# A change to a kernel

A Trainium2 kernel in Tile. Each change is traced through the code before it is run; then its result is given, and at the end why.

## The inputs

From the reference program:

~~~python
D_MODEL = 1024
BATCH = 1
SEQ = 512
DEPTH = 1
MLA_HEADS = 8
MLA_Q_LORA = 256
MLA_KV_LORA = 128
MLA_NOPE = 64
MLA_ROPE = 32
MLA_V = 64
MLA_QK = MLA_NOPE + MLA_ROPE
MLA_WIDTH = MLA_HEADS * MLA_V
ROPE_THETA = 10000.0
FOX_HEADS = 8
FOX_HEAD_DIM = 64
FOX_WIDTH = FOX_HEADS * FOX_HEAD_DIM
Q_BLOCK = 128
IN_SPLIT_SIZES = (MLA_Q_LORA, MLA_KV_LORA, MLA_ROPE, FOX_WIDTH, FOX_WIDTH, FOX_WIDTH, FOX_HEADS, D_MODEL, D_MODEL)
IN_COLS = MLA_Q_LORA + MLA_KV_LORA + MLA_ROPE + 3 * FOX_WIDTH + FOX_HEADS + 2 * D_MODEL
N_EXPERTS = 64
N_GROUPS = 8
TOPK_GROUPS = 4
TOP_K = 6
D_EXPERT = 256
D_SHARED = 256
ROUTED_SCALE = 2.5
EXPERT_BLOCK = 128
N_MOD = 6
NORM_EPS = 1e-6
NEG_INF = -1e30
HEAD_DIM = 64
H_NSA = 4
H_DIL = 6
H_SB = 6
DIL_PAIRS = ((128, 1), (512, 4), (2048, 16))
N_DIL_GROUPS = len(DIL_PAIRS)
H_PER_DIL = H_DIL // N_DIL_GROUPS
CMP_LEN = 32
CMP_STRIDE = 16
CMP_HIDDEN = 128
SEL_BLOCK = 64
SEL_TOPK = 16
WIN_NSA = 512
D_FF = 4 * D_MODEL
RMS_EPS = 1e-6
def setup_inputs(seed=0):
    out = dict(first_inputs(seed))
    for name, value in second_inputs(seed + 1).items():
        if name != "x":
            out[name + "_2"] = value
    return out
def setup_inputs(seed=0):
    import zlib
    import numpy as np
    out = dict(_drawn_inputs(seed))
    spreads = {}
    factors = {'g_mix_norm': 3.141,
     'g_q_lat': 8.0,
     'g_kv_lat': 6.682,
     'norm_mix_2': 4.624,
     'norm_mlp_2': 3.387,
     'qk_gain_nsa_2': 8.0,
     'qk_gain_dil_2': 8.0,
     'cmp_pe_2': 2.871}
    for name, (base, spread) in spreads.items():
        noise = np.random.default_rng([zlib.crc32(name.encode()), seed]).standard_normal(out[name].shape)
        drawn = base * np.exp(spread * noise) if base else spread * noise
        out[name] = jnp.asarray(drawn.astype(out[name].dtype))
    for name, factor in factors.items():
        out[name] = (out[name] * factor).astype(out[name].dtype)
    return out
~~~

## The kernel

This version passes the check below. Parts that the changes do not touch are left out, as marked.

~~~python
# ... lines 1 to 6 stand in the diff
from concourse import mybir
from concourse.bass import ds
from concourse._compat import with_exitstack
F32 = mybir.dt.float32
F32R = mybir.dt.float32r
BF = mybir.dt.bfloat16
# ... lines 13 to 15 left out
OP = mybir.AluOpType
AX = mybir.AxisListType
T, D, NCH = 512, 1024, 4
KC = D // 128
# ... lines 20 to 44 left out
class Split:
    def __init__(self, hi, lo):
        self.hi, self.lo = hi, lo
class Kern:
    def __init__(self, ctx, tc, I, out):
        self.ctx, self.tc, self.nc, self.I, self.out = ctx, tc, tc.nc, I, out
        self.keep = ctx.enter_context(tc.tile_pool(name="keep", bufs=1))
# ... lines 52 to 55 left out
    def raw(self, n):
        return self.rp.tile([128, self.RAW], F32, name="raw", bufs=self.nraw)[:, :n]
    def hilo(self, n):
        hi = self.wp.tile([128, self.HALF], F32R, name="whi", bufs=self.NHI)[:, :n]
        lo = self.wp.tile([128, self.HALF], F32R, name="wlo", bufs=self.NLO)[:, :n]
        return hi, lo
    def acc(self, name="acc"):
        return self.ps.tile([128, 512], F32, name=name, tag="acc", bufs=4)
    def sps(self, name="s"):
        return self.ps.tile([128, 512], F32, name=name, tag="s", bufs=2)
    def tps(self, name="t"):
        return self.ps.tile([128, 512], F32, name=name, tag="t", bufs=2)
    def split(self, src, hi, lo):
        self.nc.scalar.activation(hi, src, AF.Copy)
        return self.nc.vector.tensor_tensor(lo, src, hi.bitcast(F32), op=OP.subtract)
# ... lines 71 to 73 left out
    def load_w(self, w, c0, n, k0=0, nk=KC):
# ... lines 75 to 77 left out
    def split_w(self, r, after=None):
        _, nk, n = r.shape
        hi, lo = self.hilo(nk * n)
        hi = hi.rearrange("p (k n) -> p k n", n=n)
        lo = lo.rearrange("p (k n) -> p k n", n=n)
# ... lines 83 to 86 left out
    def mm3(self, out, lh, ll, rh, rl, start, stop):
        mm = self.nc.tensor.matmul
        mm(out, lh, rh, start=start, stop=False)
        mm(out, lh, rl, start=False, stop=False)
        mm(out, ll, rh, start=False, stop=stop)
    def stream(self, w, c0, n, nk=KC, k0=0):
        r = self.load_w(w, c0, n, k0, nk)
        h = min(nk, self.HALF // n)
        parts = [self.split_w(r[:, j:j + h]) for j in range(0, nk, h)]
        class B:
            def hi(_, k, s):
                return parts[k // h].hi[:, k % h, s]
            def lo(_, k, s):
                return parts[k // h].lo[:, k % h, s]
        return B()
    def proj(self, out, wb, s, act, nk=KC, ts=slice(None)):
        for k in range(nk):
            self.mm3(out[:, ts], wb.hi(k, s), wb.lo(k, s), act.hi[:, k, ts], act.lo[:, k, ts],
                     start=(k == 0), stop=(k == nk - 1))
    def proj_parts(self, out, wb, s, act):
        for k in range(KC):
            self.mm3(out, wb.hi(k, s), wb.lo(k, s), act.hi[:, k, :], act.lo[:, k, :], start=(k == 0), stop=(k == KC - 1))
            if k % 2 == 2 - 1:
# ... lines 110 to 116 stand in the diff
        with self.tc.tile_pool(name="cs", bufs=1) as tp:
            jp = tp.tile([128, 128], I32, name="jp")
            nc.gpsimd.iota(jp, pattern=[[1, 128]], base=0, channel_multiplier=-1)
            self.ident = keep.tile([128, 128], F32, name="ident")
            nc.vector.tensor_scalar(self.ident, jp[:, :128], 0.0, None, op0=OP.is_equal)
            self.identb = keep.tile([128, 128], BF, name="identb")
            nc.vector.tensor_copy(self.identb, self.ident)
            self.cmask = keep.tile([128, 128], BF, name="cmask")
            nc.vector.tensor_scalar(self.cmask, jp[:, :128], 0.0, NEG, op0=OP.is_gt, op1=OP.mult)
            self.before = keep.tile([128, 128], BF, name="before")
            nc.vector.tensor_scalar(self.before, jp[:, :128], 0.0, None, op0=OP.is_gt)
            self.onesb = keep.tile([128, 128], BF, name="onesb")
            nc.vector.memset(self.onesb, 1.0)
            self.ones = keep.tile([128, 128], F32, name="ones")
            nc.vector.memset(self.ones, 1.0)
        self.eps = keep.tile([128, 1], F32, name="eps")
        nc.vector.memset(self.eps, EPS)
        rows = self.keep.tile([96, 128], F32, name="rows")
        nc.vector.memset(rows, 0.0)
        self.col0 = {}
        at = 0
        for name in ("c", "g_mix_norm", "g_q_lat", "g_kv_lat", "norm_mix_2", "norm_mlp_2"):
            a = I[name].rearrange("o (r p) -> (o r) p", p=128)
# ... lines 140 to 145 stand in the diff
        nc.vector.tensor_copy(self.cols, pc[:, :96])
        self.cond = keep.tile([128, 8], F32, name="cond")
# ... lines 148 to 168 stand in the diff
                    self.mod_last = nc.tensor.matmul(p[32 * g:32 * g + 32], self.condb[:, k, :], r[:, u, g, :],
                                                     start=False, stop=(k == KC - 1))
            yield
        sm = pool.tile([64, 512], F32, name="msm", tag="w2k", bufs=4)
        nc.vector.tensor_copy(sm, p[:64])
        t = self.tps()
# ... lines 175 to 178 left out
        yield mc
    def mod_steps(self, j, acc):
        nc, I = self.nc, self.I
        w = I["w_mod"][0]
        def step(q):
            if q == 0:
                nc.gpsimd.memset(acc, 0.0)
                nc.sync.dma_start(acc[0:1, :], I["b_mod"][:, j * D:(j + 1) * D])
            r = self.load_w(w, j * D, D, 2 * q, 2)
            for u in range(2):
                k = 2 * q + u
                nc.vector.scalar_tensor_tensor(acc, r[:, u, :], self.cond[:, k:k + 1], acc,
# ... lines 191 to 203 left out
        for _ in range(3):
# ... lines 205 to 217 left out
    def softmax_p(self, wk, s_ps, n):
# ... lines 219 to 221 left out
        P = wk.tile([128, 512], F32, name="P", tag="P", bufs=4)
# ... lines 223 to 228 left out
        for kb in range(i + 1):
# ... lines 230 to 234 left out
    def run(g):
        for _ in g:
            pass
    @staticmethod
    def mix(g, *fs):
        f = chain(*fs)
        for _ in g:
            next(f, None)
        Kern.run(f)
    def causal_pair(self, wk, qs, ks, vs, o):
        nc = self.nc
        PTs = []
        for hs in range(2):
            PT = wk.tile([128, 4, 512], F32, name="PT", tag="PT", bufs=2)
            PTs.append(PT)
            for i in range(NCH):
# ... lines 251 to 254 left out
                P, st = self.softmax_p(wk, s, n)
# ... lines 256 to 258 left out
        po = self.acc("po")
        for kb in range(NCH):
# ... lines 261 to 264 left out
    def rope_pos(self, pool):
        self.pos = pool.tile([128, 512], I32, name="ri", tag="w2k", bufs=4)
        self.rowcast(self.pos, self.I["positions"])
    def rope_tables(self, pool):
        nc, pi = self.nc, self.pos
        tab = pool.tile([128, 4, 512], F32, name="rope", tag="o2")
        ang = tab[:, 0, :]
        nc.vector.tensor_copy(ang, pi)
        nc.vector.tensor_scalar(ang, ang, self.cst[:, 0:1], None, op0=OP.mult)
        outs = []
        magic = 12582912.0
        c1 = 6.28125
        rest = 2 * math.pi - c1
        c2 = float(np.float32(np.round(rest * 2 ** 20) / 2 ** 20))
        c3 = float(np.float32(rest - c2))
        for name, off in (("cos", 0.25), ("sin", 0.0)):
            kk = pool.tile([128, 512], F32, name="kk", tag="w2k", bufs=4)
            nc.vector.tensor_scalar(kk, ang, 1.0 / (2 * math.pi), off, op0=OP.mult, op1=OP.add)
            nc.vector.tensor_scalar(kk, kk, magic, None, op0=OP.add)
            nc.vector.tensor_scalar(kk, kk, magic, None, op0=OP.subtract)
            r = tab[:, 1 + len(outs), :]
            nc.vector.scalar_tensor_tensor(r, kk, -c1, ang, op0=OP.mult, op1=OP.add)
            nc.vector.scalar_tensor_tensor(r, kk, -c2, r, op0=OP.mult, op1=OP.add)
            nc.vector.scalar_tensor_tensor(r, kk, -c3, r, op0=OP.mult, op1=OP.add)
            if off:
                nc.vector.tensor_scalar(r, r, math.pi / 2, None, op0=OP.add)
            nc.vector.tensor_scalar(r, r, 3.1415925, -3.1415925, op0=OP.min, op1=OP.max)
            nc.scalar.activation(r, r, AF.Sin)
            outs.append(r)
        cos, sin = outs
        nc.vector.tensor_scalar(sin, sin, self.cst[:, 1:2], None, op0=OP.mult)
        return cos, sin
    def phase_a(self, ffn):
        nc, tc, I = self.nc, self.tc, self.I
        self.modd = tc.dram_tile([4, D], F32, name="modd")
        right = ExitStack()
        self.rp, self.nraw = right.enter_context(tc.tile_pool(name="ar", bufs=1, side="right")), 3
        hp = right.enter_context(tc.tile_pool(name="ah", bufs=1, side="right"))
        hT = Split(hp.tile([128, KC, T], F32R, name="hh", tag="hh"), hp.tile([128, KC, T], F32R, name="hl", tag="hl"))
        att = ExitStack()
        ap = att.enter_context(tc.tile_pool(name="aa", bufs=1, side="right"))
        def unit(name, dt=F32):
# ... lines 307 to 319 stand in the diff
        wr = w.rearrange("(k p) n -> p k n", p=128)
        lraw, lws = [], {}
        def lat_load(h):
            r = ap.tile([128, 4, NL], F32, name="lraw", tag="PT", bufs=2)
            nc.sync.dma_start(r[:, :, 0:416], wr[:, 4 * h:4 * h + 4, 0:416])
            nc.sync.dma_start(r[:, :, 416:424], wr[:, 4 * h:4 * h + 4, 1952:1960])
            lraw.append(r)
# ... lines 327 to 331 left out
        scr = unit("xscr").rearrange("p a n -> p (a n)")
        rs = self.rstd(xs, st, lambda j: scr)
        for i in range(NCH):
            nc.vector.tensor_scalar(xs[i], xs[i], rs[i], None, op0=OP.mult)
        g0 = self.col0["g_mix_norm"]
        def h_cols(half, p):
            for mc in self.mod_first(ap, half, p):
                if mc is None:
                    yield
            scc = ap.tile([128, 4], F32, name="scc", bufs=2)
            nc.vector.scalar_tensor_tensor(scc, mc[:, 1], 1.0, self.cols[:, g0 + 4 * half:g0 + 4 * half + 4], op0=OP.add, op1=OP.mult)
            for j in range(4):
                k = 4 * half + j
                t = self.tps()
                for i in range(NCH):
                    d = nc.tensor.transpose(t[:, i * 128:(i + 1) * 128], xs[i][:, k * 128:(k + 1) * 128], self.ident)
                    self.order(self.mod_last, d)
                f = w2k("hf")
                if j % 2:
                    nc.scalar.activation(f, t, AF.Identity, scale=scc[:, j:j + 1], bias=mc[:, 0, j:j + 1])
                else:
                    nc.vector.tensor_scalar(f, t, scc[:, j:j + 1], mc[:, 0, j:j + 1], op0=OP.mult, op1=OP.add)
                self.split(f, hT.hi[:, k, :], hT.lo[:, k, :])
        ql = ap.tile([128, 4, T], F32R, name="ql", tag="o0")
        kl = ap.tile([128, 4, T], F32R, name="kl", tag="o1")
        qlat = Split(ql[:, 0:2], ql[:, 2:4])
        kvlat = Split(kl[:, 0:1], kl[:, 1:2])
        def latents(half):
            for kk in range(4 * half, 4 * half + 4):
                wb, k = lat_w(kk // 2), kk % 2
                for c in range(NCH):
                    cc = slice(c * 128, (c + 1) * 128)
                    self.mm3(ps[c][:, :NL], hT.hi[:, kk, cc], hT.lo[:, kk, cc], wb.hi[:, k], wb.lo[:, k],
                             kk == 0, kk == KC - 1)
                yield
        self.run(h_cols(0, self.acc()))
# ... lines 368 to 373 stand in the diff
        self.mix(latents(0), q)
        lat_load(1)
        self.run(latents(1))
        fqt, fkt, fvt = [], [], []
        def fox_qk(g, parts=(0, 1), bank=self.acc):
            for tl, base, row in [((fqt, 416, 64), (fkt, 928, 65))[j] for j in parts]:
                wb = self.stream(w, base + g * 256, 256)
                for j in range(2):
                    t = unit("fx")
                    tl.append(t)
                    nc.gpsimd.memset(t[64:66], 1.0)
                    p = bank()
                    yield from self.proj_parts(p, wb, slice(j * 128, (j + 1) * 128), hT)
                    sc = 0.125 if tl is fqt else 1.0
                    nc.scalar.activation(t[0:64, 0, :], p[0:64], AF.Copy, scale=sc)
                    nc.scalar.activation(t[0:64, 1, :], p[64:128], AF.Copy, scale=sc)
                    pr = 2 * g + j
                    yield nc.sync.dma_start(t[row:row + 1, :, :], (Fp if tl is fqt else Fn)[2 * pr:2 * pr + 2, :])
        lts = [unit("lat") for _ in range(2)]
        class Lat:
            def __getitem__(_, i):
# ... lines 395 to 435 left out
        nc.vector.tensor_scalar(cos, cos, msc, None, op0=OP.mult)
        nc.vector.tensor_scalar(sin, sin, msc, None, op0=OP.mult)
# ... lines 438 to 471 left out
        hi, lo = self.hilo(1024)
# ... lines 473 to 479 left out
        for pr in range(4):
# ... lines 481 to 541 left out
        def fox_pair(pr):
            return heads_of(fqt, fkt, fvt, pr, 66, of)
        gt = []
        def gates(b):
            t = unit("gt")
            gt.append(t)
            wb = self.stream(w, 1960 + b * 256, 256)
            for j in range(2):
                p = self.acc()
                yield from self.proj_parts(p, wb, slice(j * 128, (j + 1) * 128), hT)
                nc.scalar.activation(t[:, j, :], p, AF.Tanh, scale=0.5)
        mods = []
        for j in range(2, 6):
            acc = []
            def first(q, j=j, acc=acc):
                if not acc:
                    acc.extend(self.mod_steps(j, ap.tile([128, D], F32, name="macc")))
                acc[q]()
            mods += [lambda q=q, f=first: f(q) for q in range(4)]
        def mod_some(n):
            for _ in range(n):
                mods.pop(0)()
                yield
        mix = self.mix
        mix(mla_pair(0), fox_qk(0, (1,)), mod_some(1))
        mix(mla_pair(1), fox_v(0), mod_some(1))
        mix(mla_pair(2), fox_qk(1), mod_some(2))
        mix(mla_pair(3), fox_v(1), mod_some(1))
# ... lines 570 to 576 stand in the diff
            wf = self.stream(I["w_o_fox"][0], b * 256, 256, nk=4)
            for j in range(2):
                m = b * 2 + j
                s = slice(j * 128, (j + 1) * 128)
                pa, pf = self.acc(), self.acc()
                self.proj(pa, wa, s, om, nk=4)
# ... lines 583 to 585 left out
                nc.vector.scalar_tensor_tensor(f, gt[m // 2][:, m % 2, :], 1.0, pa, op0=OP.add, op1=OP.mult)
                nc.vector.scalar_tensor_tensor(f2, gt[4 + m // 2][:, m % 2, :], 1.0, pf, op0=OP.add, op1=OP.mult)
                nc.vector.tensor_tensor(f, f, f2, op=OP.add)
                nc.scalar.activation(mg.hi[:, m, :], f, AF.Copy, scale=0.5)
                nc.vector.scalar_tensor_tensor(mg.lo[:, m, :], f, 0.5, mg.hi[:, m, :].bitcast(F32),
                                               op0=OP.mult, op1=OP.subtract)
# ... lines 592 to 596 left out
        with tc.tile_pool(name="wo", bufs=1, side="right") as wo:
            mgate = wo.tile([128, D], F32, name="mgate")
# ... lines 599 to 651 left out
    NB = LONE + (E - 3 - ALONE) // 2
# ... lines 653 to 657 left out
    def open_head(self):
        self.early = ExitStack()
# ... lines 660 to 662 left out
        hp = self.hp = self.hd.enter_context(self.tc.tile_pool(name="bh", bufs=1))
        self.nrm = ExitStack()
        self.np = self.nrm.enter_context(self.tc.tile_pool(name="fn", bufs=1, side="right"))
# ... lines 666 to 778 left out
        nc, I = self.nc, self.I
# ... lines 780 to 832 left out
    def expert_h(self, parts, xT, gate, name="hs"):
# ... lines 834 to 838 left out
        hs = ep.tile([128, 256], F32, name=name, bufs=2 if name == "hs" else 1)
# ... lines 840 to 842 left out
    def expert_out(self, parts, hs, y=None):
# ... lines 844 to 875 left out
    def phase_b(self):
        nc, tc, I = self.nc, self.tc, self.I
        xr, hT, hp = self.xres, self.h2T, self.hp
        E, STAT, LONE, NB = self.E, self.STAT, self.LONE, self.NB
# ... lines 880 to 930 left out
        pc = self.sps("cnt")
# ... lines 932 to 961 left out
        P = hp.tile([64, 2, NB], F32, name="P")
# ... lines 963 to 1011 left out
        po = self.sps("over")
# ... lines 1013 to 1019 left out
        po = self.sps("over")
# ... lines 1021 to 1025 left out
        po = self.sps("over")
# ... lines 1027 to 1041 left out
        self.ep = ep = ex.enter_context(tc.tile_pool(name="be", bufs=1))
# ... lines 1043 to 1087 left out
        def overflow():
# ... lines 1089 to 1091 left out
            with tc.If(more > 0):
                with tc.For_i(0, more) as q:
# ... lines 1094 to 1100 left out
                    for b in range(NCH):
                        with tc.If(ne > 128 * b):
# ... lines 1103 to 1105 left out
                            o2 = ep.tile([128, 1], F32, name="o_tokf")
                            o3 = ep.tile([128, 1], F32, name="o_gate")
# ... lines 1108 to 1115 left out
                            hs = self.expert_h(parts, xT, o3, "ho")
# ... lines 1117 to 1165 left out
    def tail(self):
        nc, xr, hT = self.nc, self.xres, self.cT
        gfin, gmix = self.gains
        G = 2
        sq2, xn2 = [self.hold.tile([128, self.RAW], F32, name="rawh", bufs=self.NP) for _ in range(2)]
        for a in range(0, NCH, G):
            self.combine(self.done, range(a, a + G))
            st = self.nst[:, a * 6:(a + G) * 6].rearrange("p (s n) -> p s n", s=6)
            xs = [xr[:, a + j, :] for j in range(G)]
# ... lines 1175 to 1203 left out
    def norm_chunk(self, pool, i, gname, hT, after=None):
# ... lines 1205 to 1222 left out
    def qk_norm(self, pool, p, gcol, dst):
        nc = self.nc
        n = p.shape[-1]
        sq = pool.tile([128, 512], F32, name="qsq", tag="w2k", bufs=3)[:, :n]
        nc.scalar.activation(sq, p, AF.Square)
        tot = self.tps()
        nc.tensor.matmul(tot[:, :n], self.bd, sq, start=True, stop=True)
        r = pool.tile([128, 512], F32, name="qr", tag="w2k", bufs=3)[:, :n]
        nc.scalar.activation(r, tot[:, :n], AF.Ln, bias=self.eps, scale=1.0 / 64)
        nc.scalar.activation(r, r, AF.Exp, scale=-0.5)
        t = pool.tile([128, 512], F32, name="qt", tag="w2k", bufs=3)[:, :n]
        nc.vector.tensor_tensor(t, r, r, op=OP.mult)
        nc.scalar.activation(sq, tot[:, :n], AF.Identity, bias=self.eps, scale=1.0 / 64)
        nc.vector.scalar_tensor_tensor(t, sq, -0.5, t, op0=OP.mult, op1=OP.mult)
        nc.vector.scalar_tensor_tensor(r, t, 1.5, r, op0=OP.add, op1=OP.mult)
        for u in range(2):
            if dst[u] is None:
                continue
            s = slice(u * 64, (u + 1) * 64)
            nc.vector.scalar_tensor_tensor(dst[u], p[s], gcol[u][s], r[s], op0=OP.mult, op1=OP.mult)
# ... lines 1243 to 1251 left out
    def phase_c(self):
        nc, tc, I = self.nc, self.tc, self.I
# ... lines 1254 to 1256 left out
        cat = cx.enter_context(tc.tile_pool(name="cat", bufs=1, side="right")).tile([128, 6, T], F32, name="cat")
# ... lines 1258 to 1263 left out
        def unit(name):
            return ap.tile([128, 2, 512], F32, name=name, tag="u4", bufs=6)
# ... lines 1266 to 1292 left out
        ntri = ap.tile([128, 128], F32R, name="ntri")
        nc.vector.tensor_scalar(ntri, self.before, -1.0, None, op0=OP.add)
        nones = ap.tile([128, 128], F32R, name="nones")
# ... lines 1296 to 1298 left out
        def nsa_q():
            qa = []
            wb = self.stream(w, 0, 256)
            for j in range(2):
                t = unit("qa")
                aug(t, cst[0:2, 6 + 2 * j:8 + 2 * j, :])
                p = self.acc()
                self.proj(p, wb, slice(j * 128, (j + 1) * 128), hT)
                self.qk_norm(ap, p, [gq[:, 0:1]] * 2, [t[0:64, u, :] for u in range(2)])
                qa.append(t)
            return qa
        def nsa_kv():
            N = 396
            kvt = ap.tile([128, 4, 128], F32, name="kvt")
            kvc, ksw = [ap.tile([128, 512], F32, name=n, tag="PTd", bufs=3).rearrange("p (c n) -> p c n", c=4)
                        for n in ("kvc", "ksw")]
            gt = ap.tile([128, 4, 12], F32, name="gt")
# ... lines 1316 to 1334 left out
            ks = unit("ks")
# ... lines 1336 to 1342 left out
        def nsa_cmp(kvc):
# ... lines 1344 to 1362 left out
            for c in range(2):
                raw = raws[c]
                nc.gpsimd.memset(raw[:, :, 31:], 0.0)
                for l in range(2):
                    rows = slice(l * 64, (l + 1) * 64)
                    for half in range(2):
                        a0 = 8 * half
                        src = t[c * 64:(c + 1) * 64, 16 * half:16 * half + 496].rearrange("p (n a l) -> p a n l", a=8, l=2)
                        nc.vector.tensor_tensor(raw[rows, a0:a0 + 8, :31], src[:, :, :, l],
                                                pe[rows, c, a0:a0 + 8, None].to_broadcast([64, 8, 31]), op=OP.add)
            yield
# ... lines 1374 to 1377 left out
            yield
            hn, tg = misc[0:64, 288:416], ap.tile([64, 512], F32, name="tg", tag="P", bufs=4)[:, :128]
# ... lines 1380 to 1384 left out
            nc.scalar.activation(tg, tg, AF.Exp, scale=-2.0 * math.sqrt(2.0 / math.pi))
            nc.vector.tensor_scalar(tg, tg, 1.0, None, op0=OP.add)
            nc.vector.reciprocal(tg, tg)
            nc.vector.tensor_tensor(hn, hn, tg, op=OP.mult)
            t = self.tps()
# ... lines 1390 to 1395 stand in the diff
            nc.tensor.matmul(p[:64, :31], w2[:, 0, :], hid[:, 0:31], start=True, stop=True)
            kf = misc[:, 416:447]
# ... lines 1398 to 1407 stand in the diff
            for j in range(2):
                p = self.acc()
                yield from self.proj_parts(p, wb, slice(j * 128, (j + 1) * 128), hT)
                fin(2 * b + j, p)
                yield
        def sb_proj(b):
            return block_proj(1804, b, sb_fin)
        def dil_proj(b):
            return block_proj(652, b, dil_fin)
        run, mix = self.run, self.mix
        dl = [None] * 6
        def dil_fin(j, p):
            t = dl[j] = unit("dqk")
# ... lines 1421 to 1426 left out
            self.qk_norm(ap, p, [gc, gc], [t[0:64, u, :] for u in range(2)])
# ... lines 1428 to 1431 left out
        def v_proj(c0, name):
            vt = ap.tile([128, 4, 384], F32, name=name)
# ... lines 1434 to 1445 left out
        def nsa_pair(pr, qt, ks, kvt, gt, kc, vc):
            po = self.acc("po")
            qs = [qt[:66, u, :] for u in range(2)]
            s = self.sps()
            for u in range(2):
# ... lines 1451 to 1454 left out
                nc.tensor.matmul(s[:, u * 124:(u + 1) * 124], self.identb, cmb, start=False, stop=True,
                                 skip_group_check=True)
            s3 = s[:, :248].rearrange("p (a n) -> p a n", n=31)
            P = ap.tile([128, 512], F32, name="Pc", tag="P", bufs=4)
# ... lines 1459 to 1472 left out
            for u in range(2):
# ... lines 1474 to 1477 left out
                pc = ap.tile([31, 512], F32, name="PTc", tag="PTd", bufs=3)
                nc.vector.tensor_copy(pc, t[:31])
                nc.tensor.matmul(po[u * 64:(u + 1) * 64], vc, pc, start=True, stop=False)
            for src in range(2):
                PTs = []
                for u in range(2):
                    PT = ap.tile([128, 4, 512], F32, name="PT", tag="PT", bufs=2)
                    for i in range(NCH):
# ... lines 1486 to 1489 left out
                        P, st = self.softmax_p(ap, s, n)
# ... lines 1491 to 1500 left out
        def dil_all(vt):
            po = self.acc("po")
            for u in range(2):
                rows = slice(u * 64, (u + 1) * 64)
                for i in range(NCH):
                    n = (i + 1) * 128
                    st = ap.tile([128, 16], F32, name="dst", bufs=2)
                    Ps = []
                    for gr in range(3):
                        k0 = max(0, i - 1) * 128 if gr == 0 else 0
                        s = self.sps()
                        m = n - k0
                        nc.tensor.matmul(s[:, :m], dl[gr][:66, u, i * 128:n], dl[3 + gr][:66, u, k0:n],
                                         start=True, stop=False)
                        nc.tensor.matmul(s[:, :m], self.identb, mk[gr][:, 512 - m:], start=False, stop=True)
                        nc.vector.tensor_reduce(st[:, gr:gr + 1], s[:, :m], axis=AX.X, op=OP.max, negate=True)
                        P = ap.tile([128, 512], F32, name="P", tag="P", bufs=4)
                        nc.scalar.activation(P[:, :m], s[:, :m], AF.Exp, bias=st[:, gr:gr + 1],
                                             accum_out=st[:, 3 + gr:4 + gr])
                        Ps.append((P, k0, m))
                    yield
                    nc.vector.tensor_reduce(st[:, 6:7], st[:, 0:3], axis=AX.X, op=OP.min)
                    nc.scalar.activation(st[:, 7:10], st[:, 0:3], AF.Exp, scale=-1.0, bias=st[:, 6:7])
                    nc.vector.tensor_tensor(st[:, 10:13], st[:, 7:10], st[:, 3:6], op=OP.mult)
                    nc.vector.tensor_reduce(st[:, 13:14], st[:, 10:13], axis=AX.X, op=OP.add)
                    nc.vector.reciprocal(st[:, 14:15], st[:, 13:14])
                    first = True
                    for gr in range(3):
                        P, k0, m = Ps[gr]
                        nc.vector.tensor_scalar(P[:, :m], P[:, :m], st[:, 7 + gr:8 + gr], st[:, 14:15],
                                                op0=OP.mult, op1=OP.mult)
                        t = self.tps()
                        for b in range(m // 128):
                            nc.tensor.transpose(t[:, b * 128:(b + 1) * 128], P[:, b * 128:(b + 1) * 128], self.ident)
                        PT = ap.tile([128, 4, 128], F32, name="PTd", tag="PTd", bufs=3)
                        src = t[:, :m].rearrange("p (k q) -> p k q", q=128)
                        nc.scalar.activation(PT[:, :m // 128], src, AF.Copy)
                        for b in range(m // 128):
                            kb = k0 // 128 + b
                            nc.tensor.matmul(po[rows, i * 128:n], vt[:, kb, (2 * gr + u) * 64:(2 * gr + u + 1) * 64],
# ... lines 1541 to 1643 stand in the diff
            for kk in range(nkk):
                if kk % 2 == 0:
                    r = self.load_w(I[name][0], 0, D, k0 + kk, 2)
                wb = self.split_w(r[:, kk % 2:kk % 2 + 1])
                for c in range(2):
                    cc = slice((2 * half + c) * 128, (2 * half + c + 1) * 128)
# ... lines 1650 to 1653 left out
            for c in range(2):
                i = 2 * half + c
# ... lines 1656 to 1659 left out
        mT = Split(hp.tile([128, KC, T], F32R, name="m_hh", tag="hh"), hp.tile([128, KC, T], F32R, name="m_hl", tag="hl"))
        nr = ExitStack()
        np_ = nr.enter_context(tc.tile_pool(name="mn", bufs=1, side="right"))
        co = Split(np_.tile([128, 6, T], F32R, name="cath"), np_.tile([128, 6, T], F32R, name="catl"))
        for k in range(6):
            self.split(cat[:, k, :], co.hi[:, k, :], co.lo[:, k, :])
# ... lines 1666 to 1669 left out
        first = self.stream(I["w_up_2"][0], 0, 256)
# ... lines 1671 to 1681 left out
        for half in range(2):
            u = Split(up.tile([128, 16, T], F32R, name="uh", bufs=1), up.tile([128, 16, T], F32R, name="ul", bufs=1))
            for b in range(8):
# ... lines 1685 to 1688 left out
                for j in range(2):
# ... lines 1690 to 1697 left out
                    self.split(f, u.hi[:, 2 * b + j, :], u.lo[:, 2 * b + j, :])
            for n in range(2):
                s = slice(n * 512, (n + 1) * 512)
                ps = [self.acc() for _ in range(NCH)]
                for q in range(4):
                    wb = self.stream(I["w_down_2"][0], n * 512, 512, nk=4, k0=half * 16 + q * 4)
# ... lines 1704 to 1709 left out
                for c in range(NCH):
                    nc.vector.tensor_tensor(xr[:, c, s], xr[:, c, s], ps[c], op=OP.add)
                    if half:
                        nc.sync.dma_start(self.out[0, c * 128:(c + 1) * 128, s], xr[:, c, s])
        uh.close()
        self.crx.close()
    def store_x(self):
        for i in range(NCH):
            self.nc.sync.dma_start(self.out[0, i * 128:(i + 1) * 128, :], self.xres[:, i, :])
# ... lines 1719 to 1725 stand in the diff
        K.open_mid()
        for i in range(NCH):
            K.nc.sync.dma_start(K.xres[:, i, :], I["x"][0, i * 128:(i + 1) * 128, :])
        if "B" in phases:
            with tc.tile_pool(name="xx", bufs=1, side="right") as xp:
                K.rp, K.nraw = xp, 2
                K.modd = tc.dram_tile([4, D], F32, name="modd")
                for j in range(2, 6):
                    for f in K.mod_steps(j, xp.tile([128, D], F32, name="macc")):
                        f()
                K.open_head()
                K.ffn_mod()
                K.head_loads()
                for half in range(2):
                    K.ffn_norm(half)
                    if half == 0:
                        K.route_setup()
                        K.route(0)
                K.nrm.close()
    if "B" in phases:
        K.phase_b()
    K.open_c()
# ... lines 1748 to 1763 left out
    arrays, I = {}, {}
# ... lines 1765 to 1767 left out
        I[name] = nc.dram_tensor(f"in_{name}_dram", a.shape, mybir.dt.from_np(a.dtype), kind="ExternalInput").ap()
# ... lines 1769 to 1773 left out
~~~

## The check

Each version is built for the chip and then run in the instruction-level simulator with its race detector on. The run must end, and the outputs must be finite and agree with the reference within bounds. A version can fail by a data race, a semaphore race, a deadlock, NaN or inf, wrong values, a read of memory that it has not written, or a refusal by the build. The simulator fills memory that was never written with NaN and refuses most reads of bytes that still belong to an earlier tile. Tile gives a tile its slot at its first write; tiles of one tag take their slots in the order in which the code first writes them, while other ready work may be reordered; a deadlock over slots is found when the kernel is built.

## Change 1, to the kernel above

~~~diff
--- before.py
+++ after.py
@@ -1,6 +1,6 @@
 import math
 from contextlib import ExitStack
-from itertools import chain
+from itertools import chain, islice
 import numpy as np
 import concourse.bass as bass
 import concourse.tile as tile
@@ -110,7 +110,8 @@
                 yield
     def rowcast(self, dst, src_row):
         self.nc.sync.dma_start(dst, src_row.to_broadcast(dst.shape))
-    def consts(self):
+    def consts(self, between=()):
+        between = iter(between)
         nc, keep, I = self.nc, self.keep, self.I
         self.cst = keep.tile([128, 8], F32, name="cst")
         nc.sync.dma_start(self.cst, I["cst"][:, :8])
@@ -140,6 +141,9 @@
             nc.sync.dma_start(rows[at:at + a.shape[0], :], a)
             self.col0[name] = at
             at += a.shape[0]
+            next(between, None)
+        for _ in between:
+            pass
         pc = self.tps()
         nc.tensor.transpose(pc[:, :96], rows, self.ident[:96, :96])
         self.cols = keep.tile([128, 96], F32, name="cols")
@@ -148,21 +152,22 @@
         self.act_last = nc.scalar.activation(self.cond, self.cols[:, :8], AF.Silu)
     def col(self, name, j):
         return self.cols[:, self.col0[name] + j:self.col0[name] + j + 1]
+    def mod_load(self, half, k2):
+        r = self.raw(2048).rearrange("p (k g n) -> p k g n", k=2, g=2)
+        w = self.I["w_mod"][0].rearrange("(k p) n -> p k n", p=128)
+        for g in range(2):
+            c0 = g * D + half * 512
+            self.nc.sync.dma_start(r[:, :, g, :], w[:, 2 * k2:2 * k2 + 2, c0:c0 + 512])
+            yield r
     def mod_first(self, pool, half, p):
         nc, I = self.nc, self.I
         if half == 0:
             self.condb = pool.tile([128, KC, 32], F32, name="condb")
-            nc.vector.tensor_copy(self.condb, self.cond[:, :, None].to_broadcast([128, KC, 32]))
-            self.brow = pool.tile([1, 4, 512], F32, name="brow", tag="o3")
-            nc.sync.dma_start(self.brow, I["b_mod"][:, 0:2048].rearrange("o (g n) -> o g n", g=4))
-        w = I["w_mod"][0].rearrange("(k p) n -> p k n", p=128)
+            self.nc.scalar.activation(self.condb, self.cond[:, :, None].to_broadcast([128, KC, 32]), AF.Copy)
         for g in range(2):
             nc.tensor.matmul(p[32 * g:32 * g + 32], self.ones[0:1, 0:32], self.brow[:, 2 * g + half, :], start=True, stop=False)
         for k2 in range(4):
-            r = self.raw(2048).rearrange("p (k g n) -> p k g n", k=2, g=2)
-            for g in range(2):
-                c0 = g * D + half * 512
-                nc.sync.dma_start(r[:, :, g, :], w[:, 2 * k2:2 * k2 + 2, c0:c0 + 512])
+            r = self.modr.pop(0) if self.modr else list(self.mod_load(half, k2))[0]
             for u in range(2):
                 k = 2 * k2 + u
                 for g in range(2):
@@ -307,13 +312,25 @@
             return ap.tile([128, 2, 512], dt, name=name, tag="u4", bufs=12)
         def w2k(name):
             return ap.tile([128, 512], F32, name=name, tag="w2k", bufs=4)
-        self.rope_pos(ap)
+        self.brow = ap.tile([1, 4, 512], F32, name="brow", tag="o3")
+        self.modr = []
         xs = []
-        for i in range(NCH):
-            xi = unit("x").rearrange("p a n -> p (a n)")
-            nc.sync.dma_start(xi, I["x"][0, i * 128:(i + 1) * 128, :])
-            xs.append(xi)
-        cos, sin = self.rope_tables(ap)
+        def early():
+            for k2 in range(2):
+                for g, r in enumerate(self.mod_load(0, k2)):
+                    if g:
+                        self.modr.append(r)
+                    yield
+                if k2 == 0:
+                    nc.sync.dma_start(self.brow, I["b_mod"][:, 0:2048].rearrange("o (g n) -> o g n", g=4))
+                    yield
+                if k2 == 1:
+                    for i in range(NCH):
+                        xi = unit("x").rearrange("p a n -> p (a n)")
+                        nc.sync.dma_start(xi, I["x"][0, i * 128:(i + 1) * 128, :])
+                        xs.append(xi)
+                        yield
+        self.consts(early())
         w = I["w_in"][0]
         ar = slice(0, None)
         NL = 424
@@ -368,6 +385,8 @@
         lat_load(0)
         lat_w(0)
         lat_w(1)
+        self.rope_pos(ap)
+        cos, sin = self.rope_tables(ap)
         ps = [self.acc() for _ in range(NCH)]
         q = h_cols(1, self.sps())
         next(q)
@@ -570,7 +589,7 @@
         mix(fox_pair(0), gates(0), mod_some(2), gates(1), mod_some(1))
         mix(fox_pair(1), gates(2), mod_some(2), gates(3), mod_some(2))
         mix(fox_pair(2), gates(4), mod_some(2), gates(5), mod_some(2))
-        mix(fox_pair(3), gates(6), gates(7))
+        mix(fox_pair(3), gates(6), gates(7), mod_some(0))
         mg = Split(hp.tile([128, KC, T], F32R, name="mgh", tag="hh"), hp.tile([128, KC, T], F32R, name="mgl", tag="hl"))
         for b in range(4):
             wa = self.stream(I["w_o_mla"][0], b * 256, 256, nk=4)
@@ -1390,6 +1409,7 @@
             nc.tensor.transpose(t[:, :64], hn, self.ident[:64, :64])
             hid = misc[:, 448:512]
             nc.vector.tensor_copy(hid, t[:, :64])
+            yield
             kc = ap.tile([128, 32], F32, name="kc")
             vc = ap.tile([31, 64], F32, name="vc")
             p = self.acc()
@@ -1398,10 +1418,11 @@
             nc.vector.memset(kf, 0.0)
             nc.vector.tensor_copy(kf[0:64], p[:64, :31])
             nc.sync.dma_start(kc[64:66, :31], cst[0:2, 12, :31])
-            self.qk_norm(ap, kf, [g[:, 1:2], None], [kc[0:64, :31], None])
             p = self.acc()
             nc.tensor.matmul(p[:31, :64], hid[:, 32:63], w2[:, 1, :], start=True, stop=True)
             nc.vector.tensor_copy(vc, p[:31, :64])
+            yield
+            self.qk_norm(ap, kf, [g[:, 1:2], None], [kc[0:64, :31], None])
             yield kc, vc
         def block_proj(c0, b, fin):
             wb = self.stream(w, c0 + 256 * b, 256)
@@ -1541,103 +1562,98 @@
                                              PT[:, b, :], start=first, stop=(gr == 2 and b == m // 128 - 1))
                             first = False
             nc.scalar.activation(cat[:, 2, :], po, AF.Copy)
-        def sb_pair(pr, vt):
+        def sb_scores(pr, u):
             tq, tk = sb[pr], sb[3 + pr]
             mm = nc.tensor.matmul
-            po = self.acc("po")
-            A = [self.sps("sbA") for _ in range(2)]
-            B = [self.tps("sbB") for _ in range(2)]
-            C = [self.acc("sbC") for _ in range(2)]
-            def at(u, kb):
-                return ((A[u], 0), (B[u], 0), (C[u], 0), (B[u], 384))[kb]
-            def score(u, kb, start):
-                t, c0 = at(u, kb)
+            A, B, C = self.sps("sbA"), self.tps("sbB"), self.acc("sbC")
+            at = [(A, 0), (B, 0), (C, 0), (B, 384)]
+            rows = slice(u * 64, (u + 1) * 64)
+            for kb, start in ((1, True), (3, False), (2, True), (0, True)):
+                t, c0 = at[kb]
                 n = 512 - kb * 128
-                rows = slice(u * 64, (u + 1) * 64)
                 mm(t[:, c0:c0 + n], tk[rows, kb * 128:(kb + 1) * 128], tq[rows, kb * 128:], start=start, stop=False,
                    skip_group_check=True)
                 mm(t[:, c0:c0 + 128], self.identb, smask, start=False, stop=True, skip_group_check=True)
-            for u in range(2):
-                score(u, 1, True)
-                score(u, 3, False)
-                score(u, 2, True)
-                score(u, 0, True)
+            return at
+        def sb_fail(at):
+            pt = ap.tile([128, 4, 512], F32R, name="sp", tag="PT", bufs=2)
+            pc = ap.tile([128, 2, 256], F32R, name="spc", bufs=2)
+            sp = {}
+            for kb, n in ((1, 512), (2, 256), (0, 512)):
+                t = at[kb][0][:, :n]
+                e = ap.tile([128, 512], F32, name="sbe", tag="P", bufs=4)[:, :n]
+                nc.scalar.activation(e, t, AF.Abs)
+                nc.scalar.activation(e, e, AF.Exp, scale=-1.0)
+                nc.scalar.activation(e, e, AF.Ln, bias=1.0)
+                nc.vector.scalar_tensor_tensor(e, t, 0.0, e, op0=OP.max, op1=OP.add)
+                h = Split(pc[:, 0], pc[:, 1]) if kb == 2 else Split(pt[:, 2 * kb], pt[:, 2 * kb + 1])
+                nc.vector.tensor_copy(h.hi, e)
+                nc.vector.tensor_tensor(h.lo, e, h.hi.bitcast(F32), op=OP.subtract)
+                sp[kb] = h
+                yield sp
+        def sb_out(po, pr, u, at, sp, vt):
+            mm = nc.tensor.matmul
+            a = {}
+            for kb, n in ((2, 256), (1, 512), (0, 512)):
+                t, c0 = at[kb]
+                for k2 in range(kb + 1, NCH):
+                    h, o2 = sp[1 if k2 == 3 else k2], at[k2][1]
+                    o = c0 + (k2 - kb) * 128
+                    for x in (h.hi, h.lo):
+                        mm(t[:, o:o + 512 - k2 * 128], nones, x[:, o2:o2 + 512 - k2 * 128], start=False, stop=False,
+                           skip_group_check=True)
+                for j, x in enumerate((sp[kb].hi, sp[kb].lo)):
+                    mm(t[:, :n], ntri, x, start=False, stop=(j == 1), skip_group_check=True)
+                a[kb] = ap.tile([128, 512], F32, name="sba", tag="PTd", bufs=3)[:, :n]
+                nc.scalar.activation(a[kb], t[:, :n], AF.Exp)
+                yield
+            for kb in range(NCH):
+                c0 = at[kb][1]
+                mm(po[u * 64:(u + 1) * 64, kb * 128:], vt[:, kb, (2 * pr + u) * 64:(2 * pr + u + 1) * 64],
+                   a[1 if kb == 3 else kb][:, c0:c0 + 512 - kb * 128], start=(kb == 0), stop=(kb == 3), skip_group_check=True)
+        def sb_pairs(prs, vt):
+            hs = [(pr, u) for pr in prs for u in range(2)]
+            ats = [sb_scores(*h) for h in hs[:2]]
             yield
-            sp = {}
-            pt = [ap.tile([128, 4, 512], F32R, name="sp", tag="PT", bufs=2) for _ in range(2)]
-            pc = ap.tile([128, 2, 512], F32R, name="spc")
-            for u in range(2):
-                for kb, t, n in ((1, B[u], 512), (2, C[u], 256), (0, A[u], 512)):
-                    t = t[:, :n]
-                    e = ap.tile([128, 512], F32, name="sbe", tag="P", bufs=4)[:, :n]
-                    nc.scalar.activation(e, t, AF.Abs)
-                    nc.scalar.activation(e, e, AF.Exp, scale=-1.0)
-                    nc.scalar.activation(e, e, AF.Ln, bias=1.0)
-                    nc.vector.scalar_tensor_tensor(e, t, 0.0, e, op0=OP.max, op1=OP.add)
-                    c2 = slice(256 * u, 256 * u + 256)
-                    h = Split(pc[:, 0, c2], pc[:, 1, c2]) if kb == 2 else Split(pt[u][:, 2 * kb], pt[u][:, 2 * kb + 1])
-                    self.split(e, h.hi, h.lo)
-                    sp[u, kb] = h
-            def part(u, kb, j):
-                h = sp[u, 1 if kb == 3 else kb]
-                c0 = at(u, kb)[1]
-                return (h.hi, h.lo)[j][:, c0:c0 + 512 - kb * 128]
-            def after(u, kb):
-                t, c0 = at(u, kb)
-                for k2 in range(kb + 1, NCH):
-                    o = c0 + (k2 - kb) * 128
-                    for j in range(2):
-                        mm(t[:, o:o + 512 - k2 * 128], nones, part(u, k2, j), start=False, stop=False,
-                           skip_group_check=True)
-            def tri(t, h):
-                for j, x in enumerate((h.hi, h.lo)):
-                    mm(t, ntri, x, start=False, stop=(j == 1), skip_group_check=True)
-            def weights(t):
-                n = t.shape[-1]
-                a = ap.tile([128, 512], F32, name="sba", tag="PTd", bufs=3)[:, :n]
-                nc.scalar.activation(a, t, AF.Exp)
-                return a
-            def out(a, u, kb, start, stop):
-                c0 = at(u, kb)[1]
-                mm(po[u * 64:(u + 1) * 64, kb * 128:], vt[:, kb, (2 * pr + u) * 64:(2 * pr + u + 1) * 64],
-                   a[:, c0:c0 + 512 - kb * 128], start=start, stop=stop, skip_group_check=True)
-            for u in range(2):
-                after(u, 2)
-                tri(C[u][:, :256], sp[u, 2])
-                aC = weights(C[u][:, :256])
-                after(u, 1)
-                tri(B[u], sp[u, 1])
-                aB = weights(B[u])
-                after(u, 0)
-                tri(A[u], sp[u, 0])
-                aA = weights(A[u])
-                out(aA, u, 0, True, False)
-                out(aB, u, 1, False, False)
-                out(aC, u, 2, False, False)
-                out(aB, u, 3, False, True)
-            nc.scalar.activation(cat[:, 3 + pr, :], po, AF.Copy)
+            sps = [list(sb_fail(at))[0] for at in ats]
+            for i, (pr, u) in enumerate(hs):
+                if u == 0:
+                    po = self.acc("po")
+                run(sb_out(po, pr, u, ats[i], sps[i], vt))
+                if i + 2 < len(hs):
+                    ats.append(sb_scores(*hs[i + 2]))
+                    if u:
+                        sps += [list(sb_fail(at))[0] for at in ats[-2:]]
+                if u:
+                    nc.scalar.activation(cat[:, 3 + pr, :], po, AF.Copy)
         kvc, kvt, gt, ks = nsa_kv()
-        qa = nsa_q()
         cmp_ = nsa_cmp(kvc)
         next(cmp_)
-        q = sb_proj(0)
-        for _ in range(5): next(q)
+        qa = nsa_q()
         next(cmp_)
-        run(q)
+        q = chain(sb_proj(0), sb_proj(1))
+        for _ in range(7): next(q)
+        next(cmp_)
+        next(cmp_)
+        for _ in range(10 - 7): next(q)
         kc, vc = next(cmp_)
-        mix(nsa_pair(0, qa[0], ks, kvt, gt, kc, vc), sb_proj(1))
+        for _ in range(2): next(q)
+        mix(nsa_pair(0, qa[0], ks, kvt, gt, kc, vc), q)
         mix(nsa_pair(1, qa[1], ks, kvt, gt, kc, vc), dil_proj(0), dil_proj(1))
         sv = v_proj(2572, "sv")
-        p = sb_pair(0, sv)
+        p = sb_pairs([0], sv)
         next(p)
         q = dil_proj(2)
         for _ in range(4): next(q, None)
         run(p)
         run(q)
         dv = v_proj(1420, "dv")
-        mix(dil_all(dv), sb_proj(2))
-        run(sb_pair(1, sv))
-        run(sb_pair(2, sv))
+        q = sb_proj(2)
+        mix(dil_all(dv), islice(q, 5))
+        p = sb_pairs([1, 2], sv)
+        next(p)
+        run(q)
+        run(p)
         att.close()
         def out_half(pool, name, act, nkk, half, fin, k0=0):
             ps = [self.acc() for _ in range(4)]
@@ -1719,7 +1735,6 @@
 @with_exitstack
 def block_kernel(ctx, tc, I, out, phases="A"):
     K = Kern(ctx, tc, I, out)
-    K.consts()
     if "A" in phases:
         K.phase_a("B" in phases)
     else:
~~~

### Trace

1. Hunks in order.
   - Import of `islice`.
   - `consts(between)` takes an iterator and steps it between row loads.
   - `mod_load` is split out of `mod_first` (tag `raw`, 3 slots).
   - `condb` moves to ScalarE. `brow` (tag `o3`) and the first two `raw` tiles are issued from `early()`, with the four `x` units (tag `u4`).
   - `rope_pos`/`rope_tables` (tags `w2k`, `o2`) move behind `lat_w(1)`.
   - `mod_some(0)` is added.
   - `nsa_cmp` gains two yields and runs `qk_norm` later.
   - `sb_pair` becomes `sb_scores`, `sb_fail`, `sb_out` and `sb_pairs` (PSUM tags `s`, `t`, `acc`; SBUF tags `PT`, `spc`, `P`, `PTd`).
   - The driver order of phase C changes, and `K.consts()` leaves `block_kernel`.

2. `consts` with `early()`. Are all loads issued, and is the right object kept? The name loop has six trips.
   - Trips 1 and 2 take the two halves of `raw` tile 0. Trip 3 takes `brow`. Trips 4 and 5 take the halves of tile 1, with the append at `g == 1`. Trip 6 takes `x` 0.
   - `for _ in between` drains the last three `x` loads and the end of the generator.
   - `modr` then holds two complete tiles and `xs` holds four.
   `next(between, None)` on the default `()` works because of `iter`.

3. `raw` slots. `mod_first(half=0)` pops tiles 0 and 1 for `k2` 0 and 1. For `k2` 2 and 3, `list(self.mod_load(half, k2))[0]` runs both DMAs and returns `r`, since both yields give the same tile.
   - Tile 2 takes the third slot. Tile 3 takes the slot of tile 0, whose matmuls are already written.
   - For half 1, `modr` is empty and every tile is loaded with `half=1`.
   Column starts 0, 1024 and then 512, 1536 match the old code.

4. Names moved by the later `consts`. `self.ones` and `self.cond` are read in `mod_first`, `self.eps` in `qk_norm`, `self.col0` at `g0`, and `self.cst` in `rope_tables`.
   - `self.consts(early())` stands before all of them, and `brow` is set before `early` runs.
   - The branch without "A" no longer calls `consts`, but a run of the whole block takes `phase_a`.
   The `cs` pool adds one [128,128] int32 tile, 512 bytes, beside the right-hand pools. The growth is small and the total cannot be formed.

5. `condb` on ScalarE is Copy of a [128,8] SBUF operand with a zero-step last dim into [128,8,32]. Partitions come from dim 0, so it is legal. The matmuls read it through a Tile dependency.

6. `rope` move. `ri` takes one `w2k` slot and the two `kk` take others. `ri` ends at the copy into `ang`, and earlier `hf`/`msm` users end with `h_cols(0)`. `tab` has `o2`, apart from `o0`, `o1` and `o3`. `cos` and `sin` are read only in later text, first visibly at `tensor_scalar(cos, cos, msc...)`. No slot cycle appears.

7. `mod_some`: 1+1+2+1, then 3, 4 and 4, make 16, the length of `mods`. The added zero pops nothing.

8. `nsa_cmp` yields. The old driver called `next` three times and unpacked the third, so exactly two plain yields came before. Now there are four plain yields and the tuple.
   - The new driver calls `next` once, once more after `nsa_q`, twice after seven steps of `q`, and then unpacks: the fifth is the tuple.
   - `kc` rows 64:66 are written by DMA and rows 0:64 by the later `qk_norm`, both before `nsa_pair` reads them. `kf` stays in `misc`.

9. Does `nsa_q` between the first two `next(cmp_)` starve a tag?
   - It uses two `u4` units, one `acc`, one `t` at a time and three `w2k` tiles. The same `u4` tiles were live together with `nsa_cmp` before, only in another order.
   - The old code ran a `sb_proj(0)` stream at that same point, so weight slots were already shared there.
   - `misc` cannot be a `w2k` tile: `qk_norm(kf)` needs all three slots while `kf` is live, and that passed.
   - The tags of `raws` are in left-out lines. Even with a shared tag, their readers depend on nothing from `nsa_q` in the printed text.

10. `q = chain(sb_proj(0), sb_proj(1))`. Each j gives four yields from `proj_parts` and one after `fin`, ten per block.
   - Seven steps end inside j=1, holding one `acc`. `nsa_cmp` takes further ones of the four and closes them.
   - Three steps finish block 0. Two more open block 1, one `acc`, and `nsa_pair` adds `po`. Capacity holds.

11. `islice(q, 5)` on `sb_proj(2)` stops after `fin(4, p)`. A sixth request ends it without advancing `q`.
   - `sb_pairs([1, 2])` then reads `sb[1]` and `sb[4]` in its first scores, both set. `sb[5]`, read by pair 2, comes from `run(q)` before `run(p)`.
   - During `run(q)`, `s` and `t` are both full and `acc` holds two C tiles plus `p`. Only an unprinted `sb_fin` could need a `t` tile; the printed lines show none.

12. `sb_pairs` loop for four halves.
   - i=0: `po` is the third `acc`. Half 0 takes three `sba` tiles of `PTd`. Scores for (2,0) then take the A, B and C slots behind it.
   - i=1: half 1 and scores (2,1). `sb_fail` runs for `ats[2]` and `ats[3]`, so `sps` reaches 4 in the right order. The two `PT` tiles reuse slots whose readers are already written.
   - i=2: a new `po` with C2, C3 and the old `po` makes four; the old one is released by the `cat` copy just written.
   - i=3 closes.
   `sb_pairs([0])` with `dil_proj(2)` suspended has C, C, `p`, `po`: four.

13. Are the suffix sums still right?
   - kb=2: k2=3 gives o=128, source 384:512 of `sp[1]`.
   - kb=1: o=128 width 256, and o=256 width 128.
   - kb=0: o=128/256/384, widths 384/256/128.
   These equal the old `after` and `part`. `a[1]` serves kb=3 at 384. All three `sba` tiles are live only until their own output matmuls.

14. PSUM flags. Score order (1 True, 3 False) keeps one clear of bank B; the Trainium skill's PSUM page says a write without the clear overwrites where the bit is clear. The output start for u=1 at partitions 64:128 clears only those quadrants, so u=0 keeps its sums.

15. `sb_fail`: `list(...)[0]` yields the one dict, complete after three trips. `spc` goes from one [128,2,512] to two [128,2,256], equal bytes. VectorE `tensor_copy` into F32R has SBUF operands, and `lo` subtracts the value actually stored.

16. Forecast: no fault follows from the printed lines. The riskiest new access is pair 1 reading `sb[4]` while `sb_proj(2)` is suspended; it is closed by the fifth yield standing after `fin(2 * b + j, p)`. The residual risk is the slot use in left-out lines of `nsa_cmp` and `sb_fin`.

Verdict before the run: it passes the check (chance of passing: 83 in 100).

### Result

The version passed the check.

## Why change 1 passed

A near version was refused by the build:

~~~text
AssertionError: scalar_tensor_tensor: in0 and in1 cannot both be in PSUM; an instruction reads at most one non-scalar input from PSUM (copy one to SBUF first)
  line 1774, in block_kernel: K.phase_c()
  line 1658, in phase_c: run(p)
  line 241, in run: for _ in g:
  line 1593, in sb_pair: nc.vector.scalar_tensor_tensor(e, t, -1.0, t, op0=OP.mult, op1=OP.min)
~~~

From that version to this one (the hunks that bear on the fault; 3 others are left out):

~~~diff
--- before.py
+++ after.py
@@ -1561,96 +1563,84 @@
                             first = False
             nc.scalar.activation(cat[:, 2, :], po, AF.Copy)
-        def sb_pair(pr, vt):
+        def sb_scores(pr, u):
             tq, tk = sb[pr], sb[3 + pr]
             mm = nc.tensor.matmul
-            po = self.acc("po")
-            A = [self.sps("sbA") for _ in range(2)]
-            B = [self.tps("sbB") for _ in range(2)]
-            C = [self.acc("sbC") for _ in range(2)]
-            def at(u, kb):
-                return ((A[u], 0), (B[u], 0), (C[u], 0), (B[u], 384))[kb]
-            def score(u, kb, start):
-                t, c0 = at(u, kb)
+            A, B, C = self.sps("sbA"), self.tps("sbB"), self.acc("sbC")
+            at = [(A, 0), (B, 0), (C, 0), (B, 384)]
+            rows = slice(u * 64, (u + 1) * 64)
+            for kb, start in ((1, True), (3, False), (2, True), (0, True)):
+                t, c0 = at[kb]
                 n = 512 - kb * 128
-                rows = slice(u * 64, (u + 1) * 64)
                 mm(t[:, c0:c0 + n], tk[rows, kb * 128:(kb + 1) * 128], tq[rows, kb * 128:], start=start, stop=False,
                    skip_group_check=True)
                 mm(t[:, c0:c0 + 128], self.identb, smask, start=False, stop=True, skip_group_check=True)
-            for u in range(2):
-                score(u, 1, True)
-                score(u, 3, False)
-                score(u, 2, True)
-                score(u, 0, True)
+            return at
+        def sb_fail(at):
+            pt = ap.tile([128, 4, 512], F32R, name="sp", tag="PT", bufs=2)
+            pc = ap.tile([128, 2, 256], F32R, name="spc", bufs=2)
+            sp = {}
+            for kb, n in ((1, 512), (2, 256), (0, 512)):
+                t = at[kb][0][:, :n]
+                e = ap.tile([128, 512], F32, name="sbe", tag="P", bufs=4)[:, :n]
+                nc.scalar.activation(e, t, AF.Abs)
+                nc.scalar.activation(e, e, AF.Exp, scale=-1.0)
+                nc.scalar.activation(e, e, AF.Ln, bias=1.0)
+                nc.vector.scalar_tensor_tensor(e, t, 0.0, e, op0=OP.max, op1=OP.add)
+                h = Split(pc[:, 0], pc[:, 1]) if kb == 2 else Split(pt[:, 2 * kb], pt[:, 2 * kb + 1])
+                nc.vector.tensor_copy(h.hi, e)
+                nc.vector.tensor_tensor(h.lo, e, h.hi.bitcast(F32), op=OP.subtract)
+                sp[kb] = h
+                yield sp
+        def sb_out(po, pr, u, at, sp, vt):
+            mm = nc.tensor.matmul
+            a = {}
+            for kb, n in ((2, 256), (1, 512), (0, 512)):
+                t, c0 = at[kb]
+                for k2 in range(kb + 1, NCH):
+                    h, o2 = sp[1 if k2 == 3 else k2], at[k2][1]
+                    o = c0 + (k2 - kb) * 128
+                    for x in (h.hi, h.lo):
+                        mm(t[:, o:o + 512 - k2 * 128], nones, x[:, o2:o2 + 512 - k2 * 128], start=False, stop=False,
+                           skip_group_check=True)
+                for j, x in enumerate((sp[kb].hi, sp[kb].lo)):
+                    mm(t[:, :n], ntri, x, start=False, stop=(j == 1), skip_group_check=True)
+                a[kb] = ap.tile([128, 512], F32, name="sba", tag="PTd", bufs=3)[:, :n]
+                nc.scalar.activation(a[kb], t[:, :n], AF.Exp)
+                yield
+            for kb in range(NCH):
+                c0 = at[kb][1]
+                mm(po[u * 64:(u + 1) * 64, kb * 128:], vt[:, kb, (2 * pr + u) * 64:(2 * pr + u + 1) * 64],
+                   a[1 if kb == 3 else kb][:, c0:c0 + 512 - kb * 128], start=(kb == 0), stop=(kb == 3), skip_group_check=True)
+        def sb_pairs(prs, vt):
+            hs = [(pr, u) for pr in prs for u in range(2)]
+            ats = [sb_scores(*h) for h in hs[:2]]
             yield
-            sp = {}
-            pt = [ap.tile([128, 4, 512], F32R, name="sp", tag="PT", bufs=2) for _ in range(2)]
-            pc = ap.tile([128, 2, 512], F32R, name="spc")
-            for u in range(2):
-                for kb, t, n in ((1, B[u], 512), (2, C[u], 256), (0, A[u], 512)):
-                    t = t[:, :n]
-                    e = ap.tile([128, 512], F32, name="sbe", tag="P", bufs=4)[:, :n]
-                    if kb:
-                        nc.vector.scalar_tensor_tensor(e, t, -1.0, t, op0=OP.mult, op1=OP.min)
-                        nc.scalar.activation(e, e, AF.Exp)
-                    else:
-                        nc.scalar.activation(e, t, AF.Abs)
-                        nc.scalar.activation(e, e, AF.Exp, scale=-1.0)
-                    nc.scalar.activation(e, e, AF.Ln, bias=1.0)
-                    nc.vector.scalar_tensor_tensor(e, t, 0.0, e, op0=OP.max, op1=OP.add)
-                    c2 = slice(256 * u, 256 * u + 256)
-                    h = Split(pc[:, 0, c2], pc[:, 1, c2]) if kb == 2 else Split(pt[u][:, 2 * kb], pt[u][:, 2 * kb + 1])
-                    self.split(e, h.hi, h.lo)
-                    sp[u, kb] = h
-            def part(u, kb, j):
-                h = sp[u, 1 if kb == 3 else kb]
-                c0 = at(u, kb)[1]
-                return (h.hi, h.lo)[j][:, c0:c0 + 512 - kb * 128]
-            def after(u, kb):
-                t, c0 = at(u, kb)
-                for k2 in range(kb + 1, NCH):
-                    o = c0 + (k2 - kb) * 128
-                    for j in range(2):
-                        mm(t[:, o:o + 512 - k2 * 128], nones, part(u, k2, j), start=False, stop=False,
-                           skip_group_check=True)
-            def tri(t, h):
-                for j, x in enumerate((h.hi, h.lo)):
-                    mm(t, ntri, x, start=False, stop=(j == 1), skip_group_check=True)
-            def weights(t):
-                n = t.shape[-1]
-                a = ap.tile([128, 512], F32, name="sba", tag="PTd", bufs=3)[:, :n]
-                nc.scalar.activation(a, t, AF.Exp)
-                return a
-            def out(a, u, kb, start, stop):
-                c0 = at(u, kb)[1]
-                mm(po[u * 64:(u + 1) * 64, kb * 128:], vt[:, kb, (2 * pr + u) * 64:(2 * pr + u + 1) * 64],
-                   a[:, c0:c0 + 512 - kb * 128], start=start, stop=stop, skip_group_check=True)
-            for u in range(2):
-                after(u, 2)
-                tri(C[u][:, :256], sp[u, 2])
-                aC = weights(C[u][:, :256])
-                after(u, 1)
-                tri(B[u], sp[u, 1])
-                aB = weights(B[u])
-                after(u, 0)
-                tri(A[u], sp[u, 0])
-                aA = weights(A[u])
-                out(aA, u, 0, True, False)
-                out(aB, u, 1, False, False)
-                out(aC, u, 2, False, False)
-                out(aB, u, 3, False, True)
-            nc.scalar.activation(cat[:, 3 + pr, :], po, AF.Copy)
+            sps = [list(sb_fail(at))[0] for at in ats]
+            for i, (pr, u) in enumerate(hs):
+                if u == 0:
+                    po = self.acc("po")
+                run(sb_out(po, pr, u, ats[i], sps[i], vt))
+                if i + 2 < len(hs):
+                    ats.append(sb_scores(*hs[i + 2]))
+                    if u:
+                        sps += [list(sb_fail(at))[0] for at in ats[-2:]]
+                if u:
+                    nc.scalar.activation(cat[:, 3 + pr, :], po, AF.Copy)
         kvc, kvt, gt, ks = nsa_kv()
-        qa = nsa_q()
         cmp_ = nsa_cmp(kvc)
         next(cmp_)
-        q = sb_proj(0)
-        for _ in range(5): next(q)
+        qa = nsa_q()
         next(cmp_)
-        run(q)
+        q = chain(sb_proj(0), sb_proj(1))
+        for _ in range(7): next(q)
+        next(cmp_)
+        next(cmp_)
+        for _ in range(10 - 7): next(q)
         kc, vc = next(cmp_)
-        mix(nsa_pair(0, qa[0], ks, kvt, gt, kc, vc), sb_proj(1))
+        for _ in range(2): next(q)
+        mix(nsa_pair(0, qa[0], ks, kvt, gt, kc, vc), q)
         mix(nsa_pair(1, qa[1], ks, kvt, gt, kc, vc), dil_proj(0), dil_proj(1))
         sv = v_proj(2572, "sv")
-        p = sb_pair(0, sv)
+        p = sb_pairs([0], sv)
         next(p)
         q = dil_proj(2)
@@ -1659,7 +1649,10 @@
         run(q)
         dv = v_proj(1420, "dv")
-        mix(dil_all(dv), sb_proj(2))
-        run(sb_pair(1, sv))
-        run(sb_pair(2, sv))
+        q = sb_proj(2)
+        mix(dil_all(dv), islice(q, 5))
+        p = sb_pairs([1, 2], sv)
+        next(p)
+        run(q)
+        run(p)
         att.close()
         def out_half(pool, name, act, nkk, half, fin, k0=0):
~~~

The easiest place to break was the failure half of the rewritten `sb_pair`, where the scores sit in PSUM banks A, B and C and VectorE works on them. The near version wrote `nc.vector.scalar_tensor_tensor(e, t, -1.0, t, op0=OP.mult, op1=OP.min)` with `t` a slice of such a bank in both tensor places, and the builder refused it: "in0 and in1 cannot both be in PSUM". That rule comes from the message. The Trainium skill's PSUM page also allows VectorE one tensor input from PSUM and says a second reads as zeros.

In `sb_fail` the negative absolute value comes from ScalarE: `nc.scalar.activation(e, t, AF.Abs)` and then `Exp` with `scale=-1.0`, one PSUM read into SBUF `e`. The remaining VectorE line, `scalar_tensor_tensor(e, t, 0.0, e, ...)`, has `t` in PSUM and `e` in SBUF, and the hi/lo pair reads only SBUF.

The reordering holds too. `islice(q, 5)` stops after `fin(4, p)`, so `sb[4]` exists when pair 1 is scored, and `run(q)` writes `sb[5]` before `run(p)`. In `sb_pairs([1, 2])` an upper bound for `acc` is two C tiles and two `po`, four of four; the old `po` is last read by the `cat` copy, which is written before the new `po` is first written.

On a chip. No chip run of this version is shown, and a pass in the simulator leaves that open.

The trace in hindsight. The forecast was right. Steps 10 to 13 carried the reordering: five yields per j, at most four `acc` tiles, and source columns 384:512 for kb=3, all of which recount. The trace did not test the memory of both tensor inputs of `scalar_tensor_tensor` in `sb_fail`; step 15 looked only at `tensor_copy` and the `lo` subtraction, so the limit the near version broke was left unexamined. Steps 9 and 11 rested partly on left-out lines of `nsa_cmp` and `sb_fin`; the pass settles for this build that neither starves a tag. Step 4 formed no space total, and the build accepted the placement.

To carry over. When elementwise work on PSUM scores is rewritten or moved between ScalarE and VectorE, list the memory of every tensor input of each VectorE instruction and allow at most one in PSUM. When a producer generator is suspended with `islice`, count its yields up to the `fin` that writes the entry read next.
